# A change to a kernel

A Trainium2 kernel in raw Bass. Each change is traced through the code before it is run; then its result is given, and at the end why.

## The inputs

From the reference program:

~~~python
D_MODEL = 1024
BATCH = 1
SEQ = 512
DEPTH = 2
HEAD_DIM = 64
Q_BLOCK = 128
EPS = 1e-6
NEG_INF = -1e30
A_HEADS = 8
A_PATTERNS = ((128, 1), (512, 4), (2048, 16))
B_HEADS = 4
B_DK = 64
B_DV = 128
B_GATE_RANK = 16
B_GATE_TAU = 16.0
B_CHUNK = 64
C_HEADS = 8
C_KV_HEADS = 2
C_WINDOW = 128
D_HEADS = 8
D_Q_RANK = 384
D_KV_RANK = 256
D_NOPE = 64
D_ROPE = 32
D_V = 64
ROPE_BASE = 10000.0
D_FF = -(-8 * D_MODEL // (3 * 256)) * 256
L0_IN_SIZES = (A_HEADS * HEAD_DIM, A_HEADS * HEAD_DIM, A_HEADS * HEAD_DIM,
               B_HEADS * B_DK, B_HEADS * B_DK, B_HEADS * B_DV, B_HEADS * B_DV, B_GATE_RANK)
L0_IN = sum(L0_IN_SIZES)
L0_MIX = A_HEADS * HEAD_DIM + B_HEADS * B_DV
L1_IN_SIZES = (C_HEADS * HEAD_DIM, C_KV_HEADS * HEAD_DIM, C_KV_HEADS * HEAD_DIM,
               D_Q_RANK, D_KV_RANK, D_ROPE)
L1_IN = sum(L1_IN_SIZES)
L1_MIX = C_HEADS * HEAD_DIM + D_HEADS * D_V
N_EVEN = (DEPTH + 1) // 2
N_ODD = DEPTH // 2
GRID_W = 64
CTX_LEN = 256
N_MIXERS = 2
def setup_inputs(seed=0):
    out = dict(first_inputs(seed))
    for name, value in second_inputs(seed + 1).items():
        if name != "x":
            out[name + "_2"] = value
    return out
def setup_inputs(seed=0):
    import zlib
    import numpy as np
    out = dict(_drawn_inputs(seed))
    spreads = {}
    factors = {'norm_ffn_post': 3.097,
     'gla_norm': 3.304,
     'mla_q_norm': 8.0,
     'mla_kv_norm': 7.469,
     'ctx_2': 2.899,
     'c_ctx_2': 3.631,
     'norm1_g_2': 2.757,
     'norm2_g_2': 3.103,
     'ga_b_in_2': 8.0,
     'ga_ln_g_2': 8.0,
     'ga_ln_b_2': 8.0,
     'ga_b_s_2': 5.233,
     'ga_b_out_2': 8.0,
     'rw_w1_2': 8.0,
     'rw_w2_2': 8.0,
     'rw_a0_2': 3.274,
     'rw_a1_2': 6.447,
     'rw_a2_2': 6.36,
     'rw_k_k_2': 172.128,
     'rw_k_a_2': 2.945,
     'rw_ln_g_2': 6.78,
     'rw_ln_b_2': 62.059,
     'moe_b_grp_2': 8.0,
     'moe_b_exp_2': 8.0,
     'swa_sinks': 24.155}
    for name, (base, spread) in spreads.items():
        noise = np.random.default_rng([zlib.crc32(name.encode()), seed]).standard_normal(out[name].shape)
        drawn = base * np.exp(spread * noise) if base else spread * noise
        out[name] = jnp.asarray(drawn.astype(out[name].dtype))
    for name, factor in factors.items():
        out[name] = (out[name] * factor).astype(out[name].dtype)
    return out
~~~

## The kernel

This version passes the check below. Parts that the changes do not touch are left out, as marked.

~~~python
import math
from contextlib import ExitStack
import numpy as np
import concourse.bass as bass
from concourse import mybir
F32 = mybir.dt.float32
F32R = mybir.dt.float32r
I32 = mybir.dt.int32
ACT = mybir.ActivationFunctionType
ALU = mybir.AluOpType
AX = mybir.AxisListType
P = 128
D = 1024
# ... lines 14 to 16 left out
KD = D // P
NT = SEQ // P
# ... lines 19 to 29 left out
    def sb(self, name, shape, dt=F32):
        return self.stack.enter_context(self.nc.sbuf_tensor(f"{self.name}_{name}", shape, dt))
# ... lines 32 to 60 left out
def keep_clock(nc, S, out, n):
    for _ in range(n):
        nc.tensor.matmul(out, S.ident[:, :], S.ident[:, :], start=True, stop=True, skip_group_check=True)
# ... lines 64 to 72 left out
        w_loaded = [st.sem(f"w_loaded{b}") for b in range(2)]
# ... lines 74 to 183 left out
    def __init__(self, nc, name, mem, w, ring, side=None):
# ... lines 185 to 190 left out
        for dst, src, done in zip(self.tiles, self.sources, self.sems):
            sp.dma_start(dst[:], src).then_inc(done, 16)
def project_split(nc, name, S, idle, hT, n_tok, jobs, parts=None, aside=None, fetch=None, shift=None, ring=4, ahead=None, stored=None):
# ... lines 194 to 197 left out
        w_hi, w_lo = ([st.sb(f"w_{n}{u}", [P, BANK], F32R) for u in range(2)] for n in ("hi", "lo"))
        x_hi, x_lo = ([st.sb(f"x_{n}{u}", [P, hT.shape[2]], F32R) for u in range(2)] for n in ("hi", "lo"))
        banks = [st.ps(f"bank{b}", [P, BANK]) for b in range(8)]
        loaded = ahead.sems if ahead else [st.sem(f"loaded{b}") for b in range(RAW)]
# ... lines 202 to 361 left out
def norm_transpose(nc, name, S, tiles, hT, cols=None, rows=None, h_dram=None, scaled=True, lo=None):
# ... lines 363 to 365 left out
    halves = -(-kd // 4)
    with Stage(nc, name) as st:
        junk = st.sb("squares", [P, width])
        ss = st.sb("sum_sq", [P, T])
# ... lines 370 to 486 left out
    far, extra = np.where(seen, delta, BIG).astype(f), np.where(seen, np.log(np.maximum(count, 1)) * 8.0, 0.0).astype(f)
# ... lines 488 to 496 left out
        self.pairs, self.first = pairs, first
# ... lines 498 to 522 left out
    va, vb, gate = vrt[:, 0], vrt[:, 1], vrt[:, 2]
    with Stage(nc, name) as st:
        logits = [[st.sb(f"logits{u}{b}", [P, W]) for b in range(2)] for u in range(2)]
# ... lines 526 to 530 left out
        cum, mid, last = st.sb("cum", [P, SEQ]), st.sb("mid", [P, SEQ]), st.sb("last", [P, SEQ])
# ... lines 532 to 536 left out
        ss, ln_ms, rstd = st.sb("sum_sq", [P, 2, 2, NT]), st.sb("ln_ms", [P, 2, 2, NT]), st.sb("rstd", [P, 2, 2, NT])
# ... lines 538 to 821 left out
        self.hi, self.lo = (mem.enter_context(nc.sbuf_tensor(f"{name}_w_{n}0", [P, 2, KD, P], F32R, side="right")) for n in ("hi", "lo"))
        self.loaded, self.hi_made = nc.alloc_semaphore(name + "_w_loaded"), nc.alloc_semaphore(name + "_w_hi_made")
# ... lines 824 to 844 left out
        w_hi, w_lo = [first.hi, st.sb("w_hi1", [P, 2, KD, P], F32R)], [first.lo, st.sb("w_lo1", [P, 2, KD, P], F32R)]
        sg = [st.sb(f"gate{u}", [P, SEQ]) for u in range(2)]
        acc = st.sb("ada", [P, 2, AC])
        acc_hi, acc_lo = (st.sb(f"ada_{n}", [P, 2, AC], F32R) for n in ("hi", "lo"))
        ones = st.sb("ones", [P, Q], F32R)
        bias = st.sb("bias", [P, AC])
        scale = st.sb("scale", [4 * KD, P])
# ... lines 852 to 855 left out
        loaded, hi_made, lo_made = st.sem("loaded"), st.sem("hi_made"), st.sem("lo_made")
# ... lines 857 to 1044 left out
    half = D_ROPE // 2
# ... lines 1046 to 1059 left out
    TURN, KPE, QN, KN, X0, X1, V = range(7)
# ... lines 1061 to 1065 left out
        logits = [[st.sb(f"logits{u}{b}", [P, W]) for b in range(2)] for u in range(2)]
# ... lines 1067 to 1070 left out
        ss, ln_ms, rstd = (st.sb(n, [P, 2, NT]) for n in ("sum_sq", "ln_ms", "rstd"))
# ... lines 1072 to 1324 left out
        loaded = st.sem("loaded")
# ... lines 1326 to 1331 left out
def project_bridge(nc, name, S, hT, w, post_row, x_tiles, dest=None, gain_row=None, lo=None, first=None, late=None, cols=None, ctx=(), ctx_rows=None, ahead=None, following=None):
    KT = w.shape[0] // P
    RAW, TAIL = len(ahead.tiles) if ahead else 3, 4
    RING = TAIL + 1
# ... lines 1336 to 1338 left out
        w_hi, w_lo = ([st.sb(f"w_{n}{u}", [P, D], F32R) for u in range(RING)] for n in ("hi", "lo"))
        x_hi, x_lo = ([st.sb(f"x_{n}{u}", [P, SEQ], F32R) for u in range(RING)] for n in ("hi", "lo"))
        rows = [st.sb("post_row", [P, D])] + ([st.sb("gain_row", [P, D])] if gain_row is not None else [])
        scaled = [st.sb(f"scaled{u}", [P, D]) for u in range(2)]
        junk = st.sb("squares", [P, D])
        ss, base, ln_ms, rstd = st.sb("sum_sq", [P, T, 2]), st.sb("base", [P, T]), st.sb("ln_ms", [P, T]), st.sb("rstd", [P, T])
        ss2, ln_ms2, rstd2 = st.sb("sum_sq2", [P, T]), st.sb("ln_ms2", [P, T]), st.sb("rstd2", [P, T])
        banks = [st.ps(f"bank{b}", [P, BANK]) for b in range(8)]
        loaded = ahead.sems if ahead else [st.sem(f"loaded{b}") for b in range(RAW)]
        rows_loaded = st.sem("rows_loaded")
        w_hi_made, w_lo_made, x_hi_made, x_lo_made = (st.sem(n) for n in ("w_hi_made", "w_lo_made", "x_hi_made", "x_lo_made"))
        step_done, part_done = st.sem("step_done"), st.sem("part_done")
        squared, rstd_step, rstd_made, gained, residual_made = (st.sem(n) for n in ("squared", "rstd_step", "rstd_made", "gained", "residual_made"))
        squared2, rstd2_step, rstd2_made, xn_made = (st.sem(n) for n in ("squared2", "rstd2_step", "rstd2_made", "xn_made"))
        turned, act_moved, dve_moved = st.sem("turned"), st.sem("act_moved"), st.sem("dve_moved")
        half = [slice(0, BANK), slice(BANK, D)]
# ... lines 1355 to 1558 left out
        ss, ln_ms, rstd = st.sb("sum_sq", [P, T]), st.sb("ln_ms", [P, T]), st.sb("rstd", [P, T])
# ... lines 1560 to 1562 left out
        act_step, rstd_made, xn_made, turned = st.sem("act_step"), st.sem("rstd_made"), st.sem("xn_made"), st.sem("turned")
# ... lines 1564 to 1629 left out
        def sb(n, shape):
            return mem.enter_context(nc.sbuf_tensor(n, shape, F32))
# ... lines 1632 to 1635 left out
        bias, wg, brow = sb("dil_bias", [P, 8, SEQ]), sb("w_gate", [16, 256]), sb("b_gate_rows", [P, 256])
# ... lines 1637 to 1664 left out
        def sb(n, shape):
            return mem.enter_context(nc.sbuf_tensor(n, shape, F32))
# ... lines 1667 to 1670 left out
        bias, sink_rows, causal = sb("swa_bias", [P, 8, 2 * P + 1]), sb("sink_rows", [P, 8]), sb("causal", [P, SEQ])
# ... lines 1672 to 1694 left out
        S.gmi_memory, S.gmi_rows = after, RowsAhead(nc, "gmi_rows", after, a["ga_w_in_2"][:, 0:BANK], 3, "right")
# ... lines 1696 to 1712 left out
    q_cols, half = np.arange(8 * HQ).reshape(8, HQ), D_ROPE // 2
# ... lines 1714 to 1729 left out
def gate_project(nc, name, S, uT, v, stats, ln_cols, ws, offset, ws_loaded, w_out, tiles, streams, gate_rows, R, H, refill):
    gain, shift = ln_cols
# ... lines 1732 to 1734 left out
    RING = TAIL + 1
    N = 2 * KT
    W = G * P
# ... lines 1738 to 1740 left out
        w_hi, w_lo = ([st.sb(f"w_{n}{u}", [P, D], F32R) for u in range(RING)] for n in ("hi", "lo"))
        x_hi, x_lo = ([st.sb(f"x_{n}{u}", [P, W], F32R) for u in range(RING)] for n in ("hi", "lo"))
# ... lines 1743 to 1745 left out
        ss, ln_ms, rstd = st.sb("sum_sq", [P, T]), st.sb("ln_ms", [P, T]), st.sb("rstd", [P, T])
        banks = [st.ps(f"bank{b}", [P, BANK]) for b in range(8)]
        loaded = [st.sem(f"loaded{b}") for b in range(RAW)]
        w_hi_made, w_lo_made, x_hi_made, x_lo_made = (st.sem(n) for n in ("w_hi_made", "w_lo_made", "x_hi_made", "x_lo_made"))
        step_done, part_done = st.sem("step_done"), st.sem("part_done")
        stat_step, ln_var_made, rstd_v_made, centre_made, normed = (st.sem(n) for n in ("stat_step", "ln_var_made", "rstd_v_made", "centre_made", "normed"))
        summed, offset_made, mixed, emptied, gated = (st.sem(n) for n in ("summed", "offset_made", "mixed", "emptied", "gated"))
        res_step, residual_made, sq_step, rstd_made, row_step, scaled, xn_made, xn_added = (
            st.sem(n) for n in ("res_step", "residual_made", "sq_step", "rstd_made", "row_step", "scaled", "xn_made", "xn_added"))
        turned, copied, logit_done, logits_made, gates_loaded = (st.sem(n) for n in ("turned", "copied", "logit_done", "logits_made", "gates_loaded"))
        consts_loaded = st.sem("consts_loaded")
        half = [slice(0, BANK), slice(BANK, D)]
        gates = [v[:, 0, 0:D], v[:, 0, D:2 * D]]
        xn = [v[:, 1, 0:D], v[:, 1, D:2 * D], v[:, 2, 0:D], v[:, 3, 0:D], v[:, 3, D:2 * D], v[:, 4, 0:D]]
        xT = [x.rearrange("p (k n) -> p k n", n=P) for x in (v[:, 2, D:2 * D], v[:, 4, D:2 * D], v[:, 5, 0:D])]
# ... lines 1761 to 1845 left out
                def logit(t, bank):
                    pe.wait_ge(copied, 2 * t + 2)
                    for d in range(KD):
                        mm = nc.tensor.matmul(bank[:, 0:36], xT_of(t)[:, d, :], R.w_route[:, d, :], start=(d == 0), stop=(d == KD - 1))
                    mm.then_inc(logit_done, 1)
# ... lines 1851 to 1979 left out
                def residual(t):
                    n = t % G
                    dve.wait_ge(part_done, t + 1)
                    if t == 0:
                        dve.wait_ge(mixed, KT)
                        dve.wait_ge(gates_loaded, 32)
                    for h in range(2):
                        residuals.mark(V.tensor_tensor(xn[t][:, half[h]], banks[2 * n + h][:], gates[streams[t]][:, half[h]], ALU.mult))
                    residuals.wait()
                    V.tensor_tensor(tiles[t], tiles[t], xn[t], ALU.add).then_inc(residual_made, 1)
# ... lines 1990 to 2038 left out
UNIT = 64
SPILL_PAIRS = (12, 8)
BASE_PAIRS = N_EXP // 2
RING = 6
# ... lines 2043 to 2047 left out
        def sb(n, shape, dt=F32):
            return st.sb(n, shape, dt)
        logits, weight = H.logits, H.weight
# ... lines 2051 to 2307 left out
                def logit(t):
                    pe.wait_ge(copied_low, t + 1)
                    pe.wait_ge(copied_high, t + 1)
                    if t >= 2:
                        pe.wait_ge(logits_made, t - 1)
                    for d in range(KD):
                        mm = nc.tensor.matmul(p_l[t % 2][:], xT[t % 2][:, d, :], R.w_route[:, d, :], start=(d == 0), stop=(d == KD - 1))
                    mm.then_inc(summed, 1)
# ... lines 2316 to 2327 left out
class LastShares:
    def __init__(self, nc, name, mem, T):
        def sb(n, shape, dt):
            return mem.enter_context(nc.sbuf_tensor(f"{name}_{n}", shape, dt))
# ... lines 2332 to 2334 left out
def experts_run(nc, name, S, spill_pairs, H, w_gu, w_d, tiles, gate_rows, token_row, spare, last, ring, slot_loaded, late, last_row, ahead):
# ... lines 2336 to 2338 left out
    halves = (slice(0, UNIT), slice(UNIT, P))
# ... lines 2340 to 2346 left out
    with Stage(nc, name) as st:
        erow, rows = H.spilled, H.rows
        xg, xT = st.sb("xg", [P, D]), st.sb("xT", [P, KD, P])
# ... lines 2350 to 2375 left out
        with st.block() as block:
            @block.sync
            def _(sp):
                def refill(i, pair):
# ... lines 2380 to 2429 left out
            def _(pe):
                spilled = spilled_pairs(pe)
                def turn_x():
# ... lines 2433 to 2450 left out
                def weights(s, half, second):
                    place = ahead.of(s, half) if second else None
# ... lines 2453 to 2596 left out
def finish_norm(nc, name, S, tiles, last, hT=None, gain=None, out=None, following=None):
# ... lines 2598 to 2600 left out
    with Stage(nc, name) as st:
# ... lines 2602 to 2608 left out
        scaled, stored = st.sem("scaled"), st.sem("stored")
        def bank(t, d):
            return banks[2 * (t % TURNS) + d // 4][:, d % 4, :]
        with st.block() as block:
# ... lines 2613 to 2643 left out
            def _(dve):
# ... lines 2645 to 2649 left out
                def finish(t):
# ... lines 2651 to 2707 left out
class Routing:
    def __init__(self, nc, name, mem, a, T, streams, spill_pairs):
        def sb(n, shape, dt=F32):
            return mem.enter_context(nc.sbuf_tensor(f"{name}_{n}", shape, dt))
        n_pairs = BASE_PAIRS + spill_pairs
        self.h = dram(nc, name + "_h", [T * P, D])
        self.h_stored = nc.alloc_semaphore(name + "_h_stored")
# ... lines 2715 to 2723 left out
def first_blocks(S, a, layer, lent, loaded):
    w_gu, w_d = a["moe_w_gu_2"][layer], a["moe_w_down_2"][layer]
    return [(lent[s, half], slot_source(s, half, w_gu, w_d), S.ring_sems[layer][s]) for s, half in loaded]
def as_blocks(memory, places):
    return {place: memory[:, n * 2 * D:(n + 1) * 2 * D].rearrange("p (k f) -> p k f", k=2) for n, place in enumerate(places)}
class ExtraSlots:
    def __init__(self, places, loaded):
        self.places, self.loaded = places, loaded
    def of(self, s, half):
        for n, (slot, side, tile) in enumerate(self.places):
# ... lines 2734 to 2740 stand in the diff
    assert 2 * spill_pairs >= 2 * T * P // UNIT - 1
    w_gu, w_d = a["moe_w_gu_2"][layer], a["moe_w_down_2"][layer]
    slot_loaded = S.ring_sems[layer]
    GU = KD // 2
    with ExitStack() as shares:
# ... lines 2746 to 2757 stand in the diff
                    moe_front(nc, name + "f", S, [t for t, _ in tiles], [w for _, w in tiles], R, sum_sq, xn, H.h, H.h_stored, H.logits, H.loads, early)
                    early = []
                route(nc, name + "r", S, H, T, spill_pairs, early)
            S.gathered = S.pool_sems[layer][0]
            experts_run(nc, name + "e", S, spill_pairs, H, w_gu, w_d, [t for t, _ in tiles], gate_rows, a["token_row"][0:T * P], spare, last, ring, slot_loaded, late, last_row, ahead)
        finish(last)
class MixerTables:
    def __init__(self, tables, late, late_loaded, step, added):
        self.tables, self.late, self.late_loaded, self.step, self.added = tables, late, late_loaded, step, added
    def load(self, sp, t):
        self.tables.load(sp, t)
        if t == self.step:
            sp.wait_ge(self.added, NA)
            sp.dma_start(*self.late).then_inc(self.late_loaded, 16)
# ... lines 2772 to 2775 left out
def gmlp(nc, S, a, x_tiles, c_tiles, hT, mods, R, H, u_memory, refill):
    tiles = x_tiles + c_tiles
    with ExitStack() as mem:
        def sb(n, shape):
            return mem.enter_context(nc.sbuf_tensor("gm_" + n, shape, F32))
        uT, v = u_memory[:].rearrange("p (h f n) -> p h f n", h=2, f=GROUPS), sb("v", [P, NA, W_GMLP])
        stats = sb("stats", [P, NA, W_GMLP // BANK, 6])
        gate_rows = [mods[w, 2 * D:3 * D].partition_broadcast(P) for w in range(2)]
        ws, offset = sb("w_s", [P, GROUPS, P]), sb("offset", [P, GROUPS, P])
        bias_u = S.second_cols[:, 2 * KD:2 * KD + W_GMLP // P]
        with ExitStack() as mem2:
# ... lines 2787 to 2789 left out
            ws_loaded = nc.alloc_semaphore("gm_w_s_loaded")
            bias_gated, bias_added = nc.alloc_semaphore("gm_bias_gated"), nc.alloc_semaphore("gm_bias_added")
# ... lines 2792 to 2837 left out
def second_block_a(nc, S, a, x_tiles, c_tiles, hT, mods):
    with ExitStack() as mem:
        R = RoutedRows(nc, "moe0", a, 0, mods[0], 2, hT[:].rearrange("p k t -> p (k t)"))
        H = Routing(nc, "moe0", mem, a, NA, 2, SPILL_PAIRS[0])
        u_memory = mem.enter_context(nc.sbuf_tensor("gm_uT", [P, GROUPS * ALL], F32))
        lent = as_blocks(u_memory, [(s, half) for s in range(3) for half in range(2)])
# ... lines 2844 to 2869 left out
HEADS, HK = 16, 64
# ... lines 2871 to 2876 left out
class TokenShift:
    def __init__(self, nc, hT, xx):
        self.nc, self.hT, self.xx = nc, hT, xx
    def shift(self, steps, k):
# ... lines 2881 to 2916 left out
class FirstHead:
    def __init__(self, nc, name, mem, a, kF, rF, cumF, aF):
        def sb(n, shape):
            return mem.enter_context(nc.sbuf_tensor(f"{name}_{n}", shape, F32, side="right"))
# ... lines 2921 to 2940 left out
def rwkv_scan(nc, name, S, a, vS, y, bonus_rows, wo, last, ahead_of):
# ... lines 2942 to 2954 left out
    with Stage(nc, name) as st:
# ... lines 2956 to 2978 left out
        w_raw, w_hi, w_lo = sb("w_raw", [P, BANK]), sb("w_hi", [P, BANK], F32R), sb("w_lo", [P, BANK], F32R)
        shift = sb("shift", [P, HK])
# ... lines 2981 to 3017 left out
        with st.block() as block:
# ... lines 3019 to 3096 left out
            def _(act):
                A = nc.scalar.activation
# ... lines 3099 to 3183 left out
            def _(dve):
# ... lines 3185 to 3189 left out
                def factor_part(c, h, at):
# ... lines 3191 to 3213 left out
                    if at in (16, 18):
# ... lines 3215 to 3218 left out
                        last = V.tensor_tensor(at_rt[h % 3][:, 1, o, :], cs(r2)[:, i], cs(e_inc)[:, o], ALU.mult)
# ... lines 3220 to 3231 left out
                def body(h, walk, ahead):
# ... lines 3233 to 3270 left out
                    def add_bonus():
# ... lines 3272 to 3275 left out
                        for rows, v in ((lo, vs[u][lo, CSTEPS::2, :]), (hi, vs[u][hi, CSTEPS:, :][:, ::-1, :][:, 1::2, :])):
                            last = V.tensor_tensor(bonus_rows[rows, :, h * HK:h * HK + HK], v, bon[rows].rearrange("p (c o) -> p c o", o=1).broadcast_to([HK, NT, HK]), ALU.mult)
# ... lines 3278 to 3309 left out
            def _(pe):
# ... lines 3311 to 3367 left out
                def body(h, walk, ahead):
# ... lines 3369 to 3377 left out
                    def bonus(crossed):
# ... lines 3379 to 3466 left out
def rwkv_tables():
    i = np.arange(CH)
    f = np.float32
    def halves(fwd, bwd):
        return np.concatenate([fwd, bwd], 0).astype(f)
    early, same = i[:, None] < i[None, :], i[:, None] == i[None, :]
# ... lines 3473 to 3485 left out
class LastWalk:
    def __init__(self, nc, name, mem):
        shapes = dict(w=[STEPS], eed=[STEPS - 1, CH], at_rt=[2, STEPS, CH], pairs=[STEPS, 4, CH], bkT=[STEPS, 2, CH], R=[STEPS, CH], v=[STEPS, HK], Sm=[HK], X=[HK], SA=[HK])
        self.memory = mem.enter_context(nc.sbuf_tensor(f"{name}_memory", [P, sum(math.prod(shape) for shape in shapes.values())], F32, side="right"))
        at = 0
        def sb(n):
            nonlocal at
            at += math.prod(shapes[n])
            names = "abc"[0:len(shapes[n])]
            return self.memory[:, at - math.prod(shapes[n]):at].rearrange(f"p ({' '.join(names)}) -> p {' '.join(names)}", **dict(zip(names, shapes[n])))
# ... lines 3496 to 3499 left out
        self.bkT = sb("bkT")
        self.R = sb("R")
# ... lines 3502 to 3508 stand in the diff
    EARLY = D - P
    early, last = slice(0, EARLY), slice(EARLY, D)
    NE, LAST = EARLY // HK, HEADS - 1
    K7 = NT
    TURNS = [(0, 0), (0, 1), (1, 0), (1, 1), (2, 0), (2, 1), (K7, 0), (3, 0), (3, 1)]
# ... lines 3514 to 3520 stand in the diff
        pair_columns, columns = st.sb("pair_columns", [P, 4, NT, 2]), st.sb("columns", [P, 3, NT])
        mean_l, var_l, ln_var_l, rstd_l = (pair_columns[:, n] for n in range(4))
        ss, ln_ms, rstd_x = (columns[:, n, :] for n in range(3))
# ... lines 3524 to 3526 left out
        g_last = x7_hi[:].bitcast(F32)
        bank = [st.ps(f"bank{n}", [P, BANK]) for n in range(8)]
# ... lines 3529 to 3536 stand in the diff
        gate_loaded = [st.sem(f"gate_loaded{u}") for u in range(2)]
        w_loaded = [st.sem(f"w_loaded{k}") for k in range(KD)]
        summed, centred, squared, var_made, ln_made, rstd_made = (st.sem(n) for n in ("summed", "centred", "squared", "var_made", "ln_made", "rstd_made"))
        join_step, joined, turned, hi_made, lo_made, part_done = (st.sem(n) for n in ("join_step", "joined", "turned", "hi_made", "lo_made", "part_done"))
        last_step, walked_products = (st.sem(n) for n in ("last_step", "walked_products"))
        LAST_CENTRED, LAST_SQUARED, LAST_VAR, LAST_LN, LAST_RSTD, LAST_JOINED = 2, 3, 4, 5, 6, 10
        res_step, residual_made, sq_step, rstd_x_made, scaled, xn_made = (st.sem(n) for n in ("res_step", "residual_made", "sq_step", "rstd_x_made", "scaled", "xn_made"))
        xn_turned, xn_copied, logit_done, logits_made = (st.sem(n) for n in ("xn_turned", "xn_copied", "logit_done", "logits_made"))
# ... lines 3545 to 3556 left out
        with st.block() as block:
            @block.sync
            def _(sp):
                def load_gate(t):
                    sp.dma_start(g[t % 2][:], gate[t * P:(t + 1) * P, early]).then_inc(gate_loaded[t % 2], 16)
                sp.dma_start(gain[:], a["rw_ln_g_2"].partition_broadcast(P)).then_inc(consts_loaded, 16)
                sp.dma_start(g_last, gate.rearrange("(t p) c -> p t c", p=P)[:, :, last]).then_inc(consts_loaded, 16)
                load_gate(0)
# ... lines 3565 to 3571 stand in the diff
                    sp.wait_ge(joined, t - 1)
                    load_gate(t)
                for dst, src in H.loads:
                    sp.dma_start(dst, src).then_inc(route_loaded, 16)
# ... lines 3576 to 3583 stand in the diff
            @block.gpsimd
            def _(pool):
                R.make(pool, 0)
            @block.tensor
            def _(pe):
# ... lines 3589 to 3637 left out
                def products(t, k, h):
# ... lines 3639 to 3642 left out
                    if h == 0:
                        pe.wait_ge(lo_made, order(t, k // 4) if k < KD - 1 else order(K7, 0))
                        if t == 0:
                            pe.wait_ge(w_loaded[k], 32)
                        if k == 0 and t == 2:
                            pe.wait_ge(y_copied, HEADS)
                        if k == 0 and t == 3:
                            pe.wait_ge(residual_made, 1)
                    bank = out[t][h]
                    nc.tensor.matmul(bank[:], xs_hi, w_hi[k][:, halves[h]], start=(k == 0), stop=False)
                    nc.tensor.matmul(bank[:], xs_hi, w_lo[k][:, halves[h]], start=False, stop=False)
                    mm = nc.tensor.matmul(bank[:], xs_lo, w_hi[k][:, halves[h]], start=False, stop=(k == KD - 1))
                    if h == 1 and k == KD - 2:
                        mm.then_inc(walked_products, 1)
# ... lines 3657 to 3676 stand in the diff
                done = 0
                for j in range(STEPS):
                    for part in (walk_state, walk_solve, walk_share):
# ... lines 3680 to 3682 left out
                        if j > 6 and j < STEPS - 1:
                            do, what = between[done]
# ... lines 3685 to 3696 left out
                        products(t, KD - 1, h)
                turn_o(3, 0)
                turn_o(3, 1)
# ... lines 3700 to 3708 stand in the diff
                squares = Chain(act, sq_step)
                def walk_x(j):
                    act.wait_ge(x_ready, walked + j + 1)
                    A(walk.X[:], x_psum, ACT.Copy).then_inc(x_copied, 1)
                def walk_sa(j):
                    act.wait_ge(sa_ready, walked + j + 1)
                    A(walk.SA[:], sa_psum, ACT.Identity, scale=walk.w[:, j:j + 1]).then_inc(sa_copied, 1)
                def walk_sm(j):
                    act.wait_ge(ds_ready, shared + j + 1)
                    A(walk.Sm[:], ds_psum, ACT.Copy).then_inc(sm_ready, 1)
                def square(t):
# ... lines 3720 to 3722 left out
                    A(sq[t % 2], y[:, t, early], ACT.Square).then_inc(squared, 1)
                def invert(t):
                    u = t % 2
                    act.wait_ge(var_made, t + 1)
                    A(ln_var[u][:], var[u][:], ACT.Ln, scale=1.0 / HK, bias=S.eps[:, 2:3]).then_inc(ln_made, 1)
                    act.wait_ge(ln_made, t + 1)
                    A(rstd[u][:], ln_var[u][:], ACT.Exp, scale=-0.5).then_inc(rstd_made, 1)
                def round_o(t, h):
# ... lines 3731 to 3734 left out
                    A(x_hi[t % 2][:, 4 * h:4 * h + n, :], tr[:, 0:n, :], ACT.Copy).then_inc(hi_made, 1)
                def join_last():
                    act.wait_ge(last_step, LAST_CENTRED)
                    A(sq_last, y[:, :, last], ACT.Square).then_inc(last_step, 1)
                    act.wait_ge(last_step, LAST_VAR)
                    A(ln_var_l, var_l, ACT.Ln, scale=1.0 / HK, bias=S.eps[:, 2:3]).then_inc(last_step, 1)
                    act.wait_ge(last_step, LAST_LN)
                    A(rstd_l, ln_var_l, ACT.Exp, scale=-0.5).then_inc(last_step, 1)
                def round_last():
                    act.wait_ge(turned, order(K7, 0))
                    A(x7_hi[:], tr[:], ACT.Copy).then_inc(hi_made, 1)
                def invert_x(t):
                    act.wait_ge(residual_made, t + 1)
                    squares.step(A(bonus[:, t, :], x_tiles[t], ACT.Square, accum_out=ss[:, t:t + 1]))
                    squares.step(A(ln_ms[:, t:t + 1], ss[:, t:t + 1], ACT.Ln, scale=1.0 / D, bias=S.eps6[:, 0:1]))
                    A(rstd_x[:, t:t + 1], ln_ms[:, t:t + 1], ACT.Exp, scale=-0.5).then_inc(rstd_x_made, 1)
                def copy_xn(t):
                    for h in range(2):
# ... lines 3753 to 3759 stand in the diff
                    walk_x(j)
                    walk_sa(j)
# ... lines 3762 to 3771 left out
                A(y[:, :, LAST * HK:D], y_psum.rearrange("p (t c) -> p t c", c=HK), ACT.Copy).then_inc(y_copied, 1)
# ... lines 3773 to 3792 left out
            def _(dve):
                V = nc.vector
                residuals = Chain(dve, res_step)
                def centre(t):
                    u = t % 2
                    V.tensor_reduce(mean[u][:], heads_of(y[:, t, early]), AX.X, ALU.add).then_inc(summed, 1)
                    dve.wait_ge(summed, t + 1)
                    V.scalar_tensor_tensor(out=heads_of(y[:, t, early]), in0=per_head(mean[u]), scalar=-1.0 / HK, in1=heads_of(y[:, t, early]), op0=ALU.mult, op1=ALU.add).then_inc(centred, 1)
# ... lines 3801 to 3803 left out
                def join(t):
# ... lines 3805 to 3812 left out
                    V.tensor_tensor(y[:, t, early], y[:, t, early], g[t % 2][:], ALU.mult).then_inc(joined, 1)
# ... lines 3814 to 3834 left out
                def residual(t):
                    if t == 0:
                        dve.wait_ge(row_loaded, 16)
                    dve.wait_ge(part_done, t + 1)
                    for h in range(2):
                        residuals.mark(V.tensor_tensor(bonus[:, t, halves[h]], out[t][h][:], row[:, halves[h]], ALU.mult))
                    residuals.wait()
                    V.tensor_tensor(x_tiles[t], x_tiles[t], bonus[:, t, :], ALU.add).then_inc(residual_made, 1)
                def normal(t):
# ... lines 3844 to 3855 stand in the diff
                join(0)
                rest_o(0, 0)
# ... lines 3858 to 3873 left out
                residual(0)
                rest_o(3, 0)
                rest_o(3, 1)
                normal(0)
                residual(1)
# ... lines 3879 to 3886 stand in the diff
                add_bias(3)
class GateWeights:
    RANK = 160
    def __init__(self, nc, a, memory, at):
        self.wa = memory.enter_context(nc.sbuf_tensor("rg_first_wa", [P, 2, KD, P], F32))
        self.tiles = {"w": self.wa[:, 0], "a": self.wa[:, 1], "g": memory.enter_context(nc.sbuf_tensor("rg_first_g", [P, KD, self.RANK], F32))}
        self.tiles_loaded = nc.alloc_semaphore("rg_first_loaded")
# ... lines 3894 to 3901 left out
def rwkv_gates(nc, name, S, a, hT, xx, c, cumF, aF, gate, ahead, pending, first_head, keys_stored, lent):
    RK = ahead.RANK
    pending, last_stores = pending
    MIX, RING, SETS = 4, 4, 4
# ... lines 3906 to 3910 left out
    with Stage(nc, name) as st:
        first, first_loaded = ahead.tiles, ahead.tiles_loaded
        st.sems += [first_loaded] + [stored for stored, _ in pending]
        second = {n: st.sb(f"second_{n}", [P, D]) for n in ("w", "a")}
# ... lines 3915 to 3922 left out
        halves = {m: (x[:, 0:W2], x[:, W2:W4]) for m, x in whole.items()} | {2: (st.sb("set2", [P, W2])[:], first_head.memory[:, 0:W2])}
# ... lines 3924 to 3936 left out
        def place(m):
# ... lines 3938 to 3953 left out
        with st.block() as block:
# ... lines 3955 to 4040 left out
            def _(act):
                A = nc.scalar.activation
# ... lines 4043 to 4129 left out
def rwkv(nc, S, a, x_tiles, c_tiles, hT, mods, mem, take_rows):
# ... lines 4131 to 4139 left out
    wo = [dram(nc, f"rw_wo_{n}", [D, D]) for n in ("hi", "lo")]
    gate = dram(nc, "rw_gate", [SEQ, D])
# ... lines 4142 to 4144 left out
    with ExitStack() as m1:
        xx = m1.enter_context(nc.sbuf_tensor("rw_xx", [P, KD, ALL], F32))
        shift = TokenShift(nc, hT, xx)
# ... lines 4148 to 4159 left out
        with ExitStack() as m2:
# ... lines 4161 to 4163 left out
            turned = [m3.enter_context(nc.sbuf_tensor(f"rw_turned{u}", [P, 4 * ALL], F32)) for u in range(2)]
            mix = m3.enter_context(nc.sbuf_tensor("rw_mix", [P, KD, ALL], F32))
            stored = [nc.alloc_semaphore(f"rp_stored{u}") for u in range(2)]
# ... lines 4167 to 4185 left out
            for q in range(2):
                jobs.append(dict(w=a["rw_wv_2"][:, q * BANK:(q + 1) * BANK], mode="T", turns=True,
                                 epi=copy_to(lambda j, n0, q=q: by_token[q][:, j, :]), stores=v_stores(q), mix=None if q else mixed(3)))
            project_split(nc, "rp", S, 0, mix, ALL, jobs, shift=shift, fetch=gate_weights, ahead=S.rp_rows, stored=stored)
            S.rp_memory.close()
            m3.close()
            walk = LastWalk(nc, "walk", mem)
            first_head = FirstHead(nc, "head", head_memory, a, kF, rF, cumF, aF)
            pending = [(stored[u], 16 * sum(len(job["stores"]) for job in jobs[u::2])) for u in range(2)], jobs[-1]["stores"]
# ... lines 4195 to 4217 stand in the diff
    out["final_g_2"] = np.ascontiguousarray(g("final_g_2"))
    for n in ("rw_w1_2", "rw_a1_2"):
        out[n] = np.ascontiguousarray(np.concatenate([g(n)[0, 0], g(n)[0, 1]], 1))
# ... lines 4221 to 4226 left out
def network(nc, a, out):
    Stage.zeroed = []
    S = Shared()
    with ExitStack() as mem:
        def sb(n, shape):
            return mem.enter_context(nc.sbuf_tensor(n, shape, F32))
        S.ring_sems = [[nc.alloc_semaphore(f"slot_loaded{l}{n}") for n in range(RING)] for l in range(2)]
        S.pool_sems = [[nc.alloc_semaphore(f"pool_dma{l}{n}") for n in range(1)] for l in range(2)]
# ... lines 4235 to 4246 left out
        def take_hT():
            taken.append(1)
            return hT_mem.enter_context(nc.sbuf_tensor(f"hT{len(taken)}", [P, KD, ALL], F32))
        def take(n, shape):
            return hT_mem.enter_context(nc.sbuf_tensor(n, shape, F32))
        hT = take_hT()
        S.take, S.take_hT, S.free_hT = take, take_hT, hT_mem.close
        mods = dram(nc, "mods", [2, 2, N_MOD * D])
        tok = "(t p) d -> p t d"
        x_tiles = [x[:, t, :] for t in range(NT)]
# ... lines 4257 to 4282 left out
~~~

## The check

Each version is built for the chip and then run in the instruction-level simulator with its race detector on. The run must end, and the outputs must be finite and agree with the reference within bounds. A version can fail by a data race, a semaphore race, a deadlock, NaN or inf, wrong values, a read of memory that it has not written, or a refusal by the build. The simulator fills memory that was never written with NaN and refuses most reads of bytes that still belong to an earlier tile. The race detector takes semaphore waits and drains, with what follows from them, as order. Queue order serves between TensorE's matmuls and transposes, except in the row-tile case below; on another engine it does not order a compute instruction's write after an earlier compute instruction's read, whatever the distance. It also counts as data races, when nothing orders them, two engines on one PSUM bank and 32-partition quadrant, reads included; two matmuls from different row tiles of one tiling mode into one bank and quadrant; and two Pool instructions in which different Q7 cores both read or both write the same 16 partitions, the cores being counted from each operand's start partition. A wait on an engine's compute instruction covers its earlier compute instructions. Most reads of SBUF or PSUM bytes last written under another tensor's name are refused, padding included.

## Change 1, to the kernel above

~~~diff
--- before.py
+++ after.py
@@ -2734,7 +2734,7 @@
             if (slot, side) == (s, half):
                 return tile, self.loaded[n]
         return None
-def moe(nc, name, S, a, layer, streams, R, H, sum_sq, gate_rows, spare, finish, lent, loaded, last_row=None):
+def moe(nc, name, S, a, layer, streams, R, H, sum_sq, gate_rows, spare, finish, lent, loaded, last_row=None, more_ahead=()):
     tiles = [(t, w) for ts, w in streams for t in ts]
     T = len(tiles)
     spill_pairs = SPILL_PAIRS[layer]
@@ -2746,12 +2746,14 @@
         last = LastShares(nc, name + "_last", shares, T)
         order = [(s, half) for s in range(RING) for half in range(2)]
         others = [place for place in order if place not in lent]
-        with nc.sbuf_tensor(f"{name}_ring", [P, len(others), 2, D], F32) as own, nc.sbuf_tensor(f"{name}_extra", [P, 2, 2, D], F32) as extra:
+        own = shares.enter_context(nc.sbuf_tensor(f"{name}_ring", [P, len(others), 2, D], F32)) if others else None
+        with nc.sbuf_tensor(f"{name}_extra", [P, 2, 2, D], F32) as extra:
             ring = dict(lent) | {place: own[:, n] for n, place in enumerate(others)}
             first = [(ring[s, half], slot_source(s, half, w_gu, w_d), slot_loaded[s]) for s, half in order if (s, half) not in loaded]
-            ahead = ExtraSlots([(0, 0, extra[:, 0]), (0, 1, extra[:, 1]), (1, 0, spare[-1].rearrange("p (k f) -> p k f", k=2))], [nc.alloc_semaphore(f"{name}_extra_loaded{n}") for n in range(3)])
+            places = [(0, 0, extra[:, 0]), (0, 1, extra[:, 1]), (1, 0, spare[-1].rearrange("p (k f) -> p k f", k=2)), *more_ahead]
+            ahead = ExtraSlots(places, [nc.alloc_semaphore(f"{name}_extra_loaded{n}") for n in range(len(places))])
             second = [(dst, slot_source(s, 2 + half, w_gu, w_d), done) for (s, half, dst), done in zip(ahead.places, ahead.loaded)]
-            early, late = first, second
+            early, late = (first, second) if first else (second, [])
             with ExitStack() as mem:
                 if sum_sq is not None:
                     xn = [mem.enter_context(nc.sbuf_tensor(f"{name}_xn{t}", [P, D], F32)) for t in range(T)]
@@ -3502,7 +3504,7 @@
         self.v = sb("v")
         self.sems = {n: nc.alloc_semaphore(f"{name}_{n}") for n in WALK_SEMS}
         self.Sm, self.X, self.SA = sb("Sm"), sb("X"), sb("SA")
-def walk_finish(nc, name, S, a, walk, y, bonus, gate, wo, x_tiles, mods, R, H, refill):
+def walk_finish(nc, name, S, a, walk, y, bonus, gate, wo, w_memory, x_tiles, mods, R, H, refill, refill_last):
     halves = [slice(0, BANK), slice(BANK, D)]
     lat = SEQ // CH
     lo, hi = slice(0, HK), slice(HK, P)
@@ -3514,7 +3516,7 @@
     with Stage(nc, name) as st:
         gain, row = st.sb("gain", [P, D]), st.sb("row", [P, D])
         g = [st.sb(f"gate{u}", [P, EARLY]) for u in range(2)]
-        w_hi, w_lo = ([st.sb(f"w_{n}{k}", [P, D], F32R) for k in range(KD)] for n in ("hi", "lo"))
+        w_hi, w_lo = ([w_memory[:, k, n, :] for k in range(KD)] for n in range(2))
         squares_of = [st.sb(f"sq{u}", [P, D]) for u in range(2)]
         sq, xT = [x[:, early] for x in squares_of], [x[:].rearrange("p (d n) -> p d n", n=P) for x in squares_of]
         mean, var, ln_var, rstd = ([st.sb(f"{n}{u}", [P, NE]) for u in range(2)] for n in ("mean", "var", "ln_var", "rstd"))
@@ -3529,8 +3531,8 @@
         x_psum, sa_psum, ds_psum, y_psum = bank[5][:, 0:HK], bank[5][:, HK:2 * HK], bank[6][:, 0:HK], bank[7][:, 0:NT * HK]
         out = [(bank[0], bank[1]), (bank[2], bank[3]), (bank[5], bank[6]), (bank[0], bank[1])]
         tr = bank[4][:].rearrange("p (d n) -> p d n", n=P)
-        turn_x = [bank[n][:].rearrange("p (d n) -> p d n", n=P) for n in (7, 4)]
-        logit_bank = bank[7][:, 0:36]
+        turn_x = [[bank[n][:].rearrange("p (d n) -> p d n", n=P) for n in pair] for pair in ((7, 4), (2, 3))]
+        logit_bank = [bank[5 + t % 2][:, 0:36] for t in range(NT)]
         x_ready, x_copied, sa_ready, sa_copied, ds_ready, sm_ready, y_ready, y_copied = (walk.sems[n] for n in WALK_SEMS)
         walked, shared = LAST * STEPS, LAST * (STEPS - 1)
         consts_loaded, row_loaded, route_loaded = (st.sem(n) for n in ("consts_loaded", "row_loaded", "route_loaded"))
@@ -3565,7 +3567,7 @@
                 load_gate(1)
                 for k in range(KD):
                     for w, src in zip((w_hi, w_lo), wo):
-                        sp.dma_start(w[k][:].bitcast(F32), src[k * P:(k + 1) * P, :]).then_inc(w_loaded[k], 16)
+                        sp.dma_start(w[k].bitcast(F32), src[k * P:(k + 1) * P, :]).then_inc(w_loaded[k], 16)
                 R.fetch_rows(sp)
                 sp.dma_start(row[:], mods[0, 2 * D:3 * D].partition_broadcast(P)).then_inc(row_loaded, 16)
                 for t in range(2, NT):
@@ -3576,8 +3578,11 @@
                 sp.wait_ge(y_copied, HEADS)
                 for dst, src, done in refill:
                     sp.dma_start(dst, src).then_inc(done, 16)
+                sp.wait_ge(part_done, NT)
+                for dst, src, done in refill_last:
+                    sp.dma_start(dst, src).then_inc(done, 16)
                 for t in range(NT):
-                    sp.wait_ge(xn_made, t + 1)
+                    sp.wait_ge(xn_made, t + 1 if t < NT - 1 else NT + 1)
                     sp.dma_start(H.h[t * P:(t + 1) * P, :], y[:, t, :]).then_inc(H.h_stored, 16)
                 sp.wait_ge(route_loaded, 16 * len(H.loads))
                 R.loaded(sp)
@@ -3657,20 +3662,23 @@
                     if h == 1 and k == KD - 1:
                         mm.then_inc(part_done, 1)
                 def turn_xn(t):
-                    pe.wait_ge(xn_made, t + 1)
                     for h in range(2):
-                        if t:
-                            pe.wait_ge(xn_copied, 2 * (t - 1) + h + 1)
-                            if h == 0:
-                                pe.wait_ge(logits_made, t)
+                        pe.wait_ge(xn_made, t + 1 + (h if t == NT - 1 else 0))
+                        if t >= 2:
+                            pe.wait_ge(xn_copied, 2 * (t - 2) + h + 1)
                         for q in range(4):
                             d = 4 * h + q
-                            mm = nc.tensor.transpose(turn_x[h][:, q, :], y[:, t, d * P:(d + 1) * P], S.ident[:, :])
+                            mm = nc.tensor.transpose(turn_x[t % 2][h][:, q, :], y[:, t, d * P:(d + 1) * P], S.ident[:, :])
                         mm.then_inc(xn_turned, 1)
                 def logit(t):
-                    pe.wait_ge(xn_copied, 2 * t + 2)
+                    if t == 0:
+                        pe.wait_ge(residual_made, 3)
+                    elif t >= 2:
+                        pe.wait_ge(logits_made, t - 1)
                     for d in range(KD):
-                        mm = nc.tensor.matmul(logit_bank, xT[t % 2][:, d, :], R.w_route[:, d, :], start=(d == 0), stop=(d == KD - 1))
+                        if d % 4 == 0:
+                            pe.wait_ge(xn_copied, 2 * t + d // 4 + 1)
+                        mm = nc.tensor.matmul(logit_bank[t], xT[t % 2][:, d, :], R.w_route[:, d, :], start=(d == 0), stop=(d == KD - 1))
                     mm.then_inc(logit_done, 1)
                 between = [(products, (0, k, h)) for k in range(KD - 1) for h in range(2)] + [(turn_o, (1, 0)), (turn_o, (1, 1))]
                 between += [(products, (1, k, h)) for k in range(KD - 1) for h in range(2)]
@@ -3700,9 +3708,16 @@
                 for k in range(KD):
                     for h in range(2):
                         products(3, k, h)
-                for t in range(NT):
-                    turn_xn(t)
-                    logit(t)
+                turn_xn(0)
+                turn_xn(1)
+                logit(0)
+                turn_xn(2)
+                logit(1)
+                pe.wait_ge(logits_made, 1)
+                keep_clock(nc, S, bank[5][:, 0:P], 8)
+                logit(2)
+                turn_xn(3)
+                logit(3)
             @block.scalar
             def _(act):
                 A = nc.scalar.activation
@@ -3753,7 +3768,7 @@
                         act.wait_ge(xn_turned, 2 * t + h + 1)
                         if t >= 2:
                             act.wait_ge(logit_done, t - 1)
-                        A(xT[t % 2][:, 4 * h:4 * h + 4, :], turn_x[h], ACT.Copy).then_inc(xn_copied, 1)
+                        A(xT[t % 2][:, 4 * h:4 * h + 4, :], turn_x[t % 2][h], ACT.Copy).then_inc(xn_copied, 1)
                 ASIDE = {1: (square, 0), 2: (square, 1), 3: (invert, 0), 8: (square, 2), 9: (invert, 1)}
                 nc.scalar.preload_act_table_set("natural_log_exp_and_others")
                 for j in range(STEPS):
@@ -3844,12 +3859,13 @@
                     if t == 0:
                         dve.wait_ge(R.made, 2)
                     dve.wait_ge(rstd_x_made, t + 1)
-                    V.scalar_tensor_tensor(out=y[:, t, :], in0=x_tiles[t], scalar=rstd_x[:, t:t + 1], in1=R.scale[0], op0=ALU.mult, op1=ALU.mult).then_inc(scaled, 1)
-                    dve.wait_ge(scaled, t + 1)
-                    V.tensor_tensor(y[:, t, :], y[:, t, :], R.shift[0], ALU.add).then_inc(xn_made, 1)
+                    for n, o in enumerate([slice(0, D)] if t < NT - 1 else halves):
+                        V.scalar_tensor_tensor(out=y[:, t, o], in0=x_tiles[t][:, o], scalar=rstd_x[:, t:t + 1], in1=R.scale[0][:, o], op0=ALU.mult, op1=ALU.mult).then_inc(scaled, 1)
+                        dve.wait_ge(scaled, t + n + 1)
+                        V.tensor_tensor(y[:, t, o], y[:, t, o], R.shift[0][:, o], ALU.add).then_inc(xn_made, 1)
                 def add_bias(t):
                     dve.wait_ge(logit_done, t + 1)
-                    V.tensor_tensor(H.logits[:, t, :], logit_bank, R.bias, ALU.add).then_inc(logits_made, 1)
+                    V.tensor_tensor(H.logits[:, t, :], logit_bank[t], R.bias, ALU.add).then_inc(logits_made, 1)
                 centre(0)
                 centre(1)
                 spread(0)
@@ -3879,8 +3895,8 @@
                 residual(2)
                 normal(1)
                 normal(2)
+                residual(3)
                 add_bias(0)
-                residual(3)
                 normal(3)
                 add_bias(1)
                 add_bias(2)
@@ -4195,23 +4211,32 @@
             keys_stored = [(stored[u], 16 * sum(len(job["stores"]) for job in jobs[u:4:2])) for u in range(2)]
             rwkv_gates(nc, "rg", S, a, hT, xx, c, cumF, aF, gate, gate_weights, pending, first_head, keys_stored, walk.memory)
     S.free_hT()
-    y, bonus = (mem.enter_context(nc.sbuf_tensor(f"rw_{n}", [P, NT, D], F32)) for n in ("y", "bonus"))
+    y_bonus = mem.enter_context(nc.sbuf_tensor("rw_y_bonus", [P, 2 * NT, D], F32))
+    y, bonus = y_bonus[:, 0:NT], y_bonus[:, NT:2 * NT]
     rwkv_scan(nc, "scan", S, a, vS, y, bonus, wo, walk, first_head)
     head_memory.close()
     R, H = take_rows()
+    with nc.sbuf_tensor("rwf_w", [P, KD, 2, D], F32R) as w_memory:
+        pass
+    ring_memory = mem.enter_context(nc.sbuf_tensor("moe1_ring", [P, KD, 2, D], F32))
     loaded = [(s, half) for s in range(2) for half in range(2)]
-    lent = as_blocks(walk.memory, loaded)
-    walk_finish(nc, "rwf", S, a, walk, y, bonus, gate, wo, x_tiles, mods, R, H, first_blocks(S, a, 1, lent, loaded))
-    return R, H, y, bonus, lent, loaded
+    loaded_last = [(s, half) for s in range(2, RING) for half in range(2)]
+    lent = as_blocks(walk.memory, loaded) | {place: ring_memory[:, n] for n, place in enumerate(loaded_last)}
+    walk_finish(nc, "rwf", S, a, walk, y, bonus, gate, wo, w_memory, x_tiles, mods, R, H,
+                first_blocks(S, a, 1, lent, loaded), first_blocks(S, a, 1, lent, loaded_last))
+    return R, H, y, bonus, lent, loaded + loaded_last
 def second_block_b(nc, S, a, x_tiles, c_tiles, hT, mods, out):
     with ExitStack() as mem:
+        rows_memory = []
         def take_rows():
             memory = mem.enter_context(nc.sbuf_tensor("moe1_rows", [P, ROWS_FLOATS + 2 * D], F32))
+            rows_memory.append(memory)
             return RoutedRows(nc, "moe1", a, 1, mods[1], 1, memory), Routing(nc, "moe1", mem, a, NT, 1, SPILL_PAIRS[1])
         R, H, y, bonus, lent, loaded = rwkv(nc, S, a, x_tiles, c_tiles, hT, mods[1], mem, take_rows)
         final_row = bonus[:, 1, :]
+        read_rows = rows_memory[0][:, 0:2 * D].rearrange("p (k f) -> p k f", k=2)
         moe(nc, "moe1", S, a, 1, ((x_tiles, 0),), R, H, None, [mods[1, 0, 5 * D:6 * D]], [y[:, t, :] for t in range(3)] + [bonus[:, 2:4, :].rearrange("p t c -> p (t c)")],
-            lambda last: finish_norm(nc, "moe1c", S, [(x, None, 0) for x in x_tiles], last, gain=final_row, out=out), lent, loaded, (final_row, a["final_g_2"]))
+            lambda last: finish_norm(nc, "moe1c", S, [(x, None, 0) for x in x_tiles], last, gain=final_row, out=out), lent, loaded, (final_row, a["final_g_2"]), [(1, 1, read_rows)])
 def rwkv_layout(inp):
     g = lambda n: np.asarray(inp[n])
     out = {n: np.ascontiguousarray(g(n)[0]) for n in ("rw_wr_2", "rw_wk_2", "rw_wv_2", "rw_wo_2", "rw_g1_2", "rw_g2_2", "rw_ln_g_2", "rw_ln_b_2")}
~~~

### Trace

**Step 1. The diff, hunk by hunk.**
- `moe` signature: adds `more_ahead=()`.
- `moe` body: `own` becomes optional and is entered on `shares`. `places` gains `more_ahead`, with one semaphore per place. `early, late` becomes `(second, [])` when `first` is empty.
- `walk_finish`: takes `w_memory` and `refill_last`. `w_hi`/`w_lo` become slices of `w_memory`.
- PSUM: `turn_x` uses banks 7,4 for even t and 2,3 for odd t. `logit_bank[t]` is bank 5,6,5,6.
- Sync: the load destination is `w[k].bitcast(F32)`. `refill_last` follows `part_done >= 4`. The last `xn_made` wait is 5.
- PE: new waits in `turn_xn` and `logit`, a new call order, and eight `keep_clock` matmuls into bank 5.
- ACT: `copy_xn` reads `turn_x[t % 2][h]`.
- DVE: `normal(3)` goes by halves, `add_bias` reads `logit_bank[t]`, and `residual(3)` precedes `add_bias(0)`.
- `rwkv`: `y_bonus` is one tensor. `rwf_w` is opened and closed, then `moe1_ring` opened. All twelve ring places are lent.
- `second_block_b`: 2·D floats of `moe1_rows` become place (1, 1).

**Step 2. Is moe's list logic right?** For layer 1, `loaded` holds 4 + 8 = 12 places and `lent` the same 12. So `others` is empty, `own` is None, and `enumerate(others)` never indexes it. `first` is empty, so `second` (4 entries: two of `extra`, `spare[-1]`, `read_rows`) goes out in `route`. For layer 0, `lent` has 6 places, `others` has 6, and `own` is 48 KiB as before. The name `moe1_ring` is opened once only, because `moe` no longer opens it for layer 1.

**Step 3. Space.** `own` now lives through `finish(last)` in layer 0, and `moe1_ring` does so in layer 1. The expert stage held the same ring plus `extra` (2·2·1024·4 = 16 KiB) plus its own tiles. The full finishing allocations are left out, so no total can be formed. In `walk_finish`, 64 KiB moves from the stage to outside it: 8·2·1024·4 = 65,536 bytes, the same amount.

**Step 4. Do `rwf_w` and `moe1_ring` share bytes safely?** `rwf_w` closes before `moe1_ring` opens with equal shape and 4-byte elements, so the stack gives the same range. The stage's tiles come after it and do not overlap. The weights are written and read under `rwf_w`, through `w[k].bitcast(F32)` and `w_hi[k][:, halves[h]]`. Expert weights are then written under `moe1_ring`. Is the second write ordered after the matmul reads? `sp.wait_ge(part_done, NT)` needs the fourth increment, made by `products(3, 7, 1)`, the last product in PE order. The Trainium skill's TensorE page states that matmuls complete in program order. The reads are closed. The earlier weight DMAs were awaited by PE through `w_loaded[k]` at 32, which closes write after write.

**Step 5. Can that sync wait hang?** Gate loads, `R.fetch_rows`, `row` and `H.loads` are all issued before it. Products need `w_loaded`, `lo_made`, `y_copied` and `residual_made`, and `residual(0)` needs `row_loaded`. None of these depends on the H stores behind the new wait.

**Step 6. Banks for the transposes.** t=0 writes banks 7 and 4. Bank 7 held `y_psum`, and PE passed `y_copied >= HEADS` at t=2, k=0. Bank 4 held `tr`. The last use before is covered by the `lo_made` waits in `products(3, …)`, unchanged. t=1 writes banks 2 and 3, which are `out[1]`, read by `residual(1)`. `turn_xn(1)` waits `xn_made >= 2`. That comes from `normal(1)`, behind `rstd_x_made >= 2`, behind `residual_made >= 2`. Closed.
t=2 reuses banks 7,4 with `xn_copied >= 1` and `>= 2`, the copies of t=0. t=3 reuses banks 2,3 with `>= 3` and `>= 4`, the copies of t=1. Both match `copy_xn`'s two increments per trip.

**Step 7. Banks for the logits.** Banks 5,6 are `out[2]`. `logit(0)` waits `residual_made >= 3`, and `logit(1)` in bank 6 is covered by that wait. `logit(2)` waits `logits_made >= 1`, so `add_bias(0)` has read bank 5. `logit(3)` waits `>= 2`, so `add_bias(1)` has read bank 6. Could `keep_clock` collide with `add_bias(0)` on bank 5? `pe.wait_ge(logits_made, 1)` stands directly before it. `logit(2)` then starts with `start=(d == 0)` and overwrites what was left.
Within `logit(t)`, waits on `xn_copied` are 2t+1 at d=0 and 2t+2 at d=4. For t=3 these are 7 and 8, the full count. `copy_xn` for t>=2 waits `logit_done >= t-1` before reusing `xT[t % 2]`.

**Step 8. Halved normal(3).** `scaled` stands at 3; the halves give 4 and 5, and the waits are 3+0+1 = 4 and 3+1+1 = 5. `xn_made` becomes 4, then 5. PE waits 4 for h=0 and 5 for h=1. Sync waits 1, 2, 3, 5. The column halves are disjoint, so no hazard arises between them.

**Step 9. Order across engines.** DVE runs residual 2, normal 1, normal 2, residual 3, bias 0, normal 3, bias 1, 2, 3. PE runs turn 0, turn 1, logit 0, turn 2, logit 1, clock, logit 2, turn 3, logit 3. `residual(3)` needs `part_done` 4, which precedes every turn. Bias 0 needs logit 0, which needs residual 2 and the copies of t=0. `turn_xn(3)` needs normal 3, which needs bias 0 already passed. `logit(3)` needs bias 1, after normal 3. ACT's exact order is left out. Copies and inversions interleaved in t order meet no cycle, since `invert_x(3)` needs only `residual_made` 4 and `copy_xn(2)` needs turn 2 and logit 1.

**Step 10. The early second loads.** They write `extra`, `bonus[:, 2:4]` and the front of `moe1_rows` during `route`. `R.scale`, `R.shift`, `R.bias` and `R.w_route` are last read inside `walk_finish`. `route` takes `H` and not `R`, and `sum_sq` is None, so `moe_front` does not run. `final_row` is `bonus[:, 1, :]` and does not overlap. `read_rows` is [P, 2, 1024], the shape of the other places. Is place (1, 1) understood by the expert loop? `weights` asks `ahead.of(s, half)`, which searches every place. The `refill` lines are left out, but mixed cases already exist (slot 1, half 0 alone).

**Step 11. Ring semaphores.** Slots 2 to 5 get two DMAs each on `slot_loaded[s]`, 32 in all, the same as `first` gave from `route`. They write `ring_memory[:, 0..7]`, and KD = 8, so indices stay in bounds.

**Step 12. Weighing.** No printed line yields a fault. The riskiest new access is the DMA of expert weights over the projection weights, closed by `sp.wait_ge(part_done, NT)`. Next is `keep_clock` in bank 5, closed by `pe.wait_ge(logits_made, 1)`. The residue of doubt is space during `finish` and the unseen expert `refill`. The forecast is a pass.

Verdict before the run: it passes the check (chance of passing: 78 in 100).

### Result

The version passed the check. It also gave the right result on a Trainium2 chip.

## Why change 1 passed

A near version failed with a data race:

~~~text
PsumBankConflict: PSUM bank conflict (core 0): DVE READ(rwf_bank5) and the earlier PE WRITE(rwf_bank5) both use PSUM bank 5, partitions 0-31, and nothing orders them: the earlier instruction is PE instruction #19627 and engine DVE is only synchronized with PE instructions through #19613.
Prior Instruction I-35276 :  PE Matmult out=[dt.float32@rwf_bank5_set+36:[[512, 128], [1, 36]]] in=[dt.float32@moe1_rows_set+3252:[[3396, 128], [1, 36]], dt.float32@rwf_sq1_set+640:[[1024, 128], [1, 128]]] start_tensor_calc=False stop_tensor_calc=False tile_size=(128, 128) tile_position=(0, 0) 
[cut]
~~~

From that version to this one:

~~~diff
--- before.py
+++ after.py
@@ -3533,5 +3533,5 @@
         tr = bank[4][:].rearrange("p (d n) -> p d n", n=P)
         turn_x = [[bank[n][:].rearrange("p (d n) -> p d n", n=P) for n in pair] for pair in ((7, 4), (2, 3))]
-        logit_bank = [bank[5][:, 36 * t:36 * t + 36] for t in range(NT)]
+        logit_bank = [bank[5 + t % 2][:, 0:36] for t in range(NT)]
         x_ready, x_copied, sa_ready, sa_copied, ds_ready, sm_ready, y_ready, y_copied = (walk.sems[n] for n in WALK_SEMS)
         walked, shared = LAST * STEPS, LAST * (STEPS - 1)
@@ -3674,4 +3674,6 @@
                     if t == 0:
                         pe.wait_ge(residual_made, 3)
+                    elif t >= 2:
+                        pe.wait_ge(logits_made, t - 1)
                     for d in range(KD):
                         if d % 4 == 0:
@@ -3712,5 +3714,6 @@
                 turn_xn(2)
                 logit(1)
-                keep_clock(nc, S, bank[6][:, 0:P], 8)
+                pe.wait_ge(logits_made, 1)
+                keep_clock(nc, S, bank[5][:, 0:P], 8)
                 logit(2)
                 turn_xn(3)
~~~

The easiest place to break is the router logits in PSUM. `add_bias(t)` on DVE reads the bank that `logit(t)` filled while PE runs ahead.

Here `logit_bank[t]` is `bank[5 + t % 2][:, 0:36]`. So `logit(1)` writes bank 6 while `add_bias(0)` may read bank 5. For reuse, `pe.wait_ge(logits_made, t - 1)` holds `logit(2)` until count 1 and `logit(3)` until count 2. `pe.wait_ge(logits_made, 1)` stands before `keep_clock` writes bank 5.

The near version put all four results in bank 5 at columns `36 * t`, with no `logits_made` wait. Its message names a PE write at offset 36, the columns of t = 1. The stationary operand `xT[1][:, d, :]` at `rwf_sq1_set+640` gives d = 640 / 128 = 5. That is a matmul of `logit(1)`; the DVE read is likely `add_bias(0)`, whose `logit_done` wait covers only `logit(0)`.

The columns are disjoint, but the deciding rule is by bank and quadrant: the Trainium skill's PSUM page says that two engines on one bank and 32-partition quadrant collide even at disjoint columns, and the message applies that rule.

The trace in hindsight. The forecast was right. Step 7 decided it: it traced banks 5,6,5,6, the `logits_made` counts 1 and 2, and the wait before `keep_clock`.

Step 9 has one false count: "`copy_xn(2)` needs turn 2 and logit 1". The line is `act.wait_ge(logit_done, t - 1)`, so t = 2 waits for count 1, which `logit(0)` gives. No cycle follows either way.

Step 9 rested on ACT's left-out order, step 10 on the unseen `RoutedRows` layout and expert `refill`, and step 3 on a space total that could not be formed. The pass settles those doubts for the build and the simulator, and the chip gave the right result.

To carry over. When a change lets PE start the next small matmul result before DVE has read the last one, compare the PSUM banks and quadrants and not the columns, and check that each reuse of a bank and quadrant, filler matmuls included, is ordered after the read by a semaphore wait or what follows from one.
